# A change to a kernel

A Trainium2 kernel in Tile. Each change is traced through the code before it is run; then its result is given, and at the end why.

## The inputs

From the reference program:

~~~python
D_MODEL = 1024
BATCH = 1
SEQ = 512
DEPTH = 1
RET_HEADS = 8
RET_DK = 64
RET_DV = 128
DN_HEADS = 8
DN_DK = 128
DN_DV = 128
CHUNK = 128
SHORT_CONV = 4
FFN_CONV = 3
D_FF = 2816
ROPE_BASE = 10000.0
EPS = 1e-6
GN_EPS = 1e-5
RET_QK = RET_HEADS * RET_DK
RET_V = RET_HEADS * RET_DV
DN_QK = DN_HEADS * DN_DK
DN_V = DN_HEADS * DN_DV
SPLITS = (RET_QK, RET_QK, RET_V, RET_V, DN_QK, DN_QK, DN_V, DN_V, DN_HEADS, DN_HEADS, D_MODEL, D_MODEL)
D_IN = sum(SPLITS)
DN_CONV_CH = 2 * DN_QK + DN_V
kernel_name = "retention_gated_deltanet_convffn_hybrid"
_drawn_inputs = setup_inputs
def setup_inputs(seed: int = 0) -> dict:
    key = jax.random.key(seed)
    ks = jax.random.split(key, 20)
    f32 = jnp.float32
    nrm = lambda k, shape, s: jax.random.normal(k, shape, f32) * s
    dt = jnp.exp(jax.random.uniform(ks[6], (DEPTH, DN_HEADS), f32, np.log(1e-3), np.log(1e-1)))
    return {
        "x": jax.random.normal(ks[0], (BATCH, SEQ, D_MODEL), f32),
        "g_mix": 1.0 + nrm(ks[1], (DEPTH, D_MODEL), 0.05),
        "w_in": nrm(ks[2], (DEPTH, D_MODEL, D_IN), D_MODEL ** -0.5),
        "ret_norm_g": 1.0 + nrm(ks[3], (DEPTH, RET_V), 0.05),
        "dn_conv_w": nrm(ks[4], (DEPTH, SHORT_CONV, DN_CONV_CH), SHORT_CONV ** -0.5),
        "dn_a_log": jnp.log(jax.random.uniform(ks[5], (DEPTH, DN_HEADS), f32, 1.0, 16.0)),
        "dn_dt_bias": dt + jnp.log(-jnp.expm1(-dt)),
        "dn_norm_g": 1.0 + nrm(ks[7], (DEPTH, DN_DV), 0.05),
        "w_ret_br": nrm(ks[8], (DEPTH, RET_V, D_MODEL), RET_V ** -0.5),
        "w_dn_br": nrm(ks[9], (DEPTH, DN_V, D_MODEL), DN_V ** -0.5),
        "w_o": nrm(ks[10], (DEPTH, D_MODEL, D_MODEL), D_MODEL ** -0.5),
        "g_ffn": 1.0 + nrm(ks[11], (DEPTH, D_MODEL), 0.05),
        "w_up": nrm(ks[12], (DEPTH, D_MODEL, 2 * D_FF), D_MODEL ** -0.5),
        "ffn_conv_w": nrm(ks[13], (DEPTH, FFN_CONV, 2 * D_FF), FFN_CONV ** -0.5),
        "ffn_conv_b": nrm(ks[14], (DEPTH, 2 * D_FF), 0.01),
        "w_down": nrm(ks[15], (DEPTH, D_FF, D_MODEL), D_FF ** -0.5),
        "g_final": 1.0 + nrm(ks[16], (D_MODEL,), 0.05),
    }
def setup_inputs(seed=0):
    import zlib
    import numpy as np
    out = dict(_drawn_inputs(seed))
    spreads = {}
    factors = {'ret_norm_g': 3.634, 'dn_norm_g': 3.374, 'ffn_conv_b': 8.0}
    for name, (base, spread) in spreads.items():
        noise = np.random.default_rng([zlib.crc32(name.encode()), seed]).standard_normal(out[name].shape)
        drawn = base * np.exp(spread * noise) if base else spread * noise
        out[name] = __import__('jax').numpy.asarray(drawn.astype(out[name].dtype))
    for name, factor in factors.items():
        out[name] = (out[name] * factor).astype(out[name].dtype)
    return out
~~~

## The kernel

This version passes the check below.

~~~python
import heapq
from contextlib import ExitStack
import numpy as np
import concourse.bacc as bacc
import concourse.bass as bass
import concourse.tile as tile
from concourse import bass_utils, mybir
F32 = mybir.dt.float32
F32R = mybir.dt.float32r
AF = mybir.ActivationFunctionType
ALU = mybir.AluOpType
PSUM = bass.MemoryType.PSUM
DRAM = bass.MemoryType.DRAM
P = 128
T = 512
D = 1024
NT = T // P
KT = D // P
H = 8
RDK = 64
DFF = 2816
NF = DFF // P
EPS = 1e-6
GN_EPS = 1e-5
DK_SCALE = 128 ** -0.5
RQ, RK, RV, RG, DQ, DK_, DV_, DZ, DB, GR, GD = (
    0, 512, 1024, 2048, 3072, 4096, 5120, 6144, 7168, 7184, 8208)
P_CW, P_RG, P_DG, P_FW, P_FB, P_BA, P_GM, P_GF, P_N = 0, 96, 104, 105, 237, 281, 409, 417, 425
C_ID, C_U, C_QD, C_VD, C_GC, C_RC, C_RS, C_N = 0, 128, 256, 768, 776, 780, 1036, 1292
def weight_blocks():
    b = []
    for h in range(H):
        b += [("c", "w_in", o + h * P) for o in (DK_, DQ, DV_)]
    for o in (RQ, RK, RV, RV + 512):
        b += [("r", "w_in", 2 * i, o) for i in range(4)]
    b += [("c", "w_in", DZ + c * P) for c in range(8)]
    b += [("c", "w_in", RG + c * P) for c in range(8)]
    for c in range(8):
        b += [("c", "w_in", GD + c * P), ("c", "w_in", GR + c * P),
              ("c", "w_dn_br", c * P), ("c", "w_ret_br", c * P)]
    for o in (0, 512):
        b += [("r", "w_o", 2 * i, o) for i in range(4)]
    for j in range(NF):
        b += [("c", "w_up", j * P), ("c", "w_up", DFF + j * P)]
    for o in (0, 512):
        b += [("r", "w_down", 2 * i, o) for i in range(NF // 2)]
    return b
BLOCKS = weight_blocks()
class Order:
    HOP = 0.2
    def __init__(self):
        self.clock = 0.0
        self.free = {}
        self.tasks = []
        self.n = 0
        self.now = None
        self.done = None
    def issue(self, engine, us):
        at = self.clock if self.now is None else self.now
        self.done = self.free[engine] = max(self.free.get(engine, 0.0), at) + us
    def product(self, us):
        self.clock += us
        self.done = self.clock
    def spawn(self, gen, after=0.0):
        self.n += 1
        heapq.heappush(self.tasks, ((self.clock if self.now is None else self.now) + after, self.n, gen))
    def poll(self):
        while self.tasks and self.tasks[0][0] <= self.clock:
            at, _, gen = heapq.heappop(self.tasks)
            self.now, self.done = at, None
            try:
                more = next(gen) or 0.0
                at = (at if self.done is None else self.done + self.HOP) + more
                self.n += 1
                heapq.heappush(self.tasks, (at, self.n, gen))
            except StopIteration:
                pass
            self.now = None
    def hold(self, cond):
        while not cond():
            self.clock = max(self.clock, self.tasks[0][0])
            self.poll()
class Engine:
    def __init__(self, order, name, engine, cost):
        self.order, self.name, self.engine, self.cost = order, name, engine, cost
    def __getattr__(self, op):
        f = getattr(self.engine, op)
        def call(out, *args, **kw):
            n = 1
            for d in out.shape[1:]:
                n *= d
            self.order.issue(self.name, self.cost(n) + (0.09 if "accum_out" in kw else 0.0))
            return f(out, *args, **kw)
        return call
class Products:
    def __init__(self, order, engine):
        self.order, self.engine = order, engine
    def matmul(self, out, lhsT, rhs, start, stop):
        m = max(lhsT.shape[-1], out.shape[-1])
        if lhsT.dtype == F32R:
            self.order.product(max(256, out.shape[-1]) / 2400)
        else:
            self.order.product(max(2 * m, 4 * out.shape[-1], 64) / 2400)
        self.engine.matmul(out, lhsT, rhs, start=start, stop=stop)
    def transpose(self, out, in_, identity):
        self.order.product(0.108)
        self.engine.transpose(out, in_, identity)
def body(nc, tc, ctx, io):
    sp = nc.sync
    order = Order()
    spawn, poll, hold = order.spawn, order.poll, order.hold
    vec = Engine(order, "vec", nc.vector, lambda n: 0.08 + 0.00104 * n)
    act = Engine(order, "act", nc.scalar, lambda n: 0.12 + 0.00085 * n)
    pool = Engine(order, "pool", nc.gpsimd, lambda n: 0.3 + 0.001 * n)
    pe = Products(order, nc.tensor)
    const = ctx.enter_context(tc.tile_pool(name="const", bufs=1))
    heap = ctx.enter_context(tc.tile_pool(name="heap", bufs=1))
    wp = ctx.enter_context(tc.tile_pool(name="wp", bufs=1))
    mini = ctx.enter_context(tc.tile_pool(name="mini", bufs=1))
    psp = ctx.enter_context(tc.tile_pool(name="psp", bufs=8, space=PSUM))
    dram = ctx.enter_context(tc.tile_pool(name="dram", bufs=1, space=DRAM))
    mix = ExitStack()
    small = mix.enter_context(tc.tile_pool(name="small", bufs=1))
    late = []
    HEAP, HEAP2, RAWB, WB = 62, 20, 3, 4
    def S(name, dt=F32):
        return heap.tile([P, T], dt, name=name, tag="s", bufs=HEAP)
    def S2(name, dt=F32):
        return late[0].tile([P, T], dt, name=name, tag="s2", bufs=HEAP2)
    def s4(name, n=4, bufs=16):
        return mini.tile([P, n], F32, name=name, tag=f"n{n}", bufs=bufs)
    def PS(name):
        return psp.tile([P, T], F32, name=name, tag="ps")
    def v3(ap, n=4):
        return ap.rearrange("p (n f) -> p n f", n=n)
    def bc(ap, f=P):
        return ap.unsqueeze(2).to_broadcast([ap.shape[0], ap.shape[1], f])
    def ck(n, f=P):
        return slice(n * f, (n + 1) * f)
    raws, ready = {}, {}
    def fetch(i):
        if i < len(BLOCKS) and i not in raws:
            raws[i] = wp.tile([P, D], F32, name="wraw", tag="wraw", bufs=RAWB)
            sp.dma_start(raws[i], io["w"][i])
    def weights(i):
        raw = raws[i]
        hi = wp.tile([P, D], F32R, name="whi", tag="whi", bufs=WB)
        act.copy(hi, raw)
        yield
        lo = wp.tile([P, D], F32R, name="wlo", tag="wlo", bufs=WB)
        vec.tensor_tensor(lo, raw, hi.bitcast(F32), ALU.subtract)
        ready[i] = (hi, lo)
    cursor = [0]
    def take(kind):
        i = cursor[0]
        cursor[0] += 1
        assert BLOCKS[i][0] == kind
        if i + WB - 1 < len(BLOCKS):
            spawn(weights(i + WB - 1))
        fetch(i + WB)
        hold(lambda: i in ready)
        hi, lo = ready.pop(i)
        n = 8 if kind == "c" else 2
        return v3(hi, n), v3(lo, n)
    def mm3(ps, whi, wlo, xhi, xlo, start, stop):
        pe.matmul(ps, whi, xhi, start=start, stop=False)
        pe.matmul(ps, whi, xlo, start=False, stop=False)
        pe.matmul(ps, wlo, xhi, start=False, stop=stop)
    def dense_c(x, name):
        whi, wlo = take("c")
        ps = PS(name)
        for k in range(KT):
            mm3(ps, whi[:, k], wlo[:, k], x[0][k], x[1][k], k == 0, k == KT - 1)
            poll()
        return ps
    def dense_r(pss, x, k0=0, nb=4, last=KT, done=None):
        for i in range(nb):
            whi, wlo = take("r")
            hold(lambda: x[1][k0 + 2 * i + 1] is not None)
            for t in range(NT):
                for kk in range(2):
                    k = k0 + 2 * i + kk
                    mm3(pss[t], x[0][k][:, ck(t)], x[1][k][:, ck(t)], whi[:, kk], wlo[:, kk],
                        k == 0, k == last - 1)
                    poll()
                if done and i == nb - 1:
                    spawn(done(t))
    cst = const.tile([P, 256], F32, name="cst")
    cst2 = small.tile([P, C_N - 256], F32, name="cst2")
    prm = const.tile([P, P_N], F32, name="prm")
    ident = cst[:, C_ID:C_ID + P]
    umask = cst[:, C_U:C_U + P]
    ones = const.tile([P, P], F32, name="ones")
    vec.memset(ones, 1.0)
    mhalf = const.tile([P, 4], F32, name="mhalf")
    vec.memset(mhalf, -0.5)
    def rsqrt(out, ms):
        pool.tensor_tensor(out, ms, mhalf[:, :out.shape[1]], ALU.pow)
    def load_rows(src, n, S=S):
        g = [S(f"{n}{i}") for i in range(2)]
        for i in range(2):
            sp.dma_start(g[i], src[ck(i, T)].partition_broadcast(P))
        return g
    def row_scale(ssq, out):
        r = s4("rs", 1)
        vec.scalar_tensor_tensor(r, ssq[:, :1], EPS, ssq[:, 1:], ALU.add, ALU.add)
        yield
        rsqrt(out, r)
    def half_ssq(ssq, i, half, junk):
        if i == 0:
            act.activation(junk, half, AF.Square, scale=1.0 / 32.0, accum_out=ssq[:, i:i + 1])
        else:
            vec.scalar_tensor_tensor(junk, half, 1.0 / 1024.0, half, ALU.mult, ALU.mult, accum_out=ssq[:, i:i + 1])
    def split(dst_hi, dst_lo, src, scale=None):
        if scale is None:
            act.copy(dst_hi, src)
            yield
            vec.tensor_tensor(dst_lo, src, dst_hi.bitcast(F32), ALU.subtract)
        else:
            act.activation(dst_hi, src, AF.Identity, scale=scale)
            yield
            vec.scalar_tensor_tensor(dst_lo, src, scale, dst_hi.bitcast(F32), ALU.mult, ALU.subtract)
    def transpose4(src, name):
        pt = PS(name)
        for n in range(NT):
            pe.transpose(pt[:, ck(n)], src[:, ck(n)], ident)
        return pt
    xv = io["x"].rearrange("(t p) d -> t p d", p=P)
    x_in = [[S(f"x{t}{i}") for i in range(2)] for t in range(NT)]
    for t in range(NT):
        for i in range(2):
            sp.dma_start(x_in[t][i], xv[t, :, ck(i, T)])
        if t == 0:
            sp.dma_start(cst, io["cst"][:, :256])
        if t == 1:
            sp.dma_start(prm, io["prm"])
            fetch(0)
    for i in range(1, WB):
        fetch(i)
    alog = const.tile([P, H], F32, name="alog")
    sp.dma_start(alog, io["dn_a_log"].partition_broadcast(P))
    dtb = const.tile([P, H], F32, name="dtb")
    sp.dma_start(dtb, io["dn_dt_bias"].partition_broadcast(P))
    sp.dma_start(cst2, io["cst"][:, 256:])
    xs_all = [None] * NT
    def norm_in(t):
        xs = [S(f"xs{t}{i}") for i in range(2)]
        ssq = s4("ssqx", 2)
        for i in range(2):
            half_ssq(ssq, i, x_in[t][i], xs[i])
        yield
        rr = s4("rr", 1)
        yield from row_scale(ssq, rr)
        yield
        for i in range(2):
            vec.tensor_scalar(xs[i], x_in[t][i], rr, None, ALU.mult)
        xs_all[t] = xs
    for t in range(NT):
        spawn(norm_in(t), 3.6 + 1.5 * t)
    ba_hi = const.tile([P, 8 * 16], F32R, name="ba_hi")
    ba_lo = const.tile([P, 8 * 16], F32R, name="ba_lo")
    spawn(split(ba_hi, ba_lo, prm[:, P_BA:P_BA + P]), 7.5)
    ba_hi, ba_lo = v3(ba_hi, 8), v3(ba_lo, 8)
    for i in range(WB - 1):
        spawn(weights(i), 9.0 + 1.5 * i)
    uhi = [S(f"uhi{k}", F32R) for k in range(KT)]
    ulo = [S(f"ulo{k}", F32R) for k in range(KT)]
    u = (uhi, ulo)
    pba = PS("pba")
    for hf in range(2):
        hold(lambda: xs_all[2 * hf] and xs_all[2 * hf + 1])
        pts = []
        for k2 in range(KT // 2):
            pt = PS("pt")
            for kk in range(2):
                k = 2 * k2 + kk
                for t in range(2):
                    pe.transpose(pt[:, ck(2 * kk + t)], xs_all[2 * hf + t][k // 4][:, ck(k % 4)], ident)
                spawn(split(uhi[k][:, ck(hf, 256)], ulo[k][:, ck(hf, 256)], pt[:, ck(kk, 256)],
                            prm[:, P_GM + k:P_GM + k + 1]))
                poll()
    hold(lambda: not order.tasks)
    for hf in range(2):
        for k in range(KT):
            c = ck(hf, 256)
            mm3(pba[:16, c], ba_hi[:, k], ba_lo[:, k], uhi[k][:, c], ulo[k][:, c], k == 0, k == KT - 1)
    def t48(name):
        return const.tile([P, NT, H], F32, name=name)
    def hn(name):
        return const.tile([P, H, NT], F32, name=name)
    def flat(a):
        return a.rearrange("p h n -> p (h n)")
    beta, G, eG, egl, ekd = hn("beta"), hn("G"), hn("eG"), hn("egl"), hn("ekd")
    g_dram = dram.tile([32, P], F32, name="g_dram")
    e_dram = dram.tile([32, P], F32, name="e_dram")
    have = set()
    def decays(pba):
        ba_c = const.tile([16, T], F32, name="ba_c")
        act.copy(ba_c, pba[:16])
        yield
        pbt = PS("pbt")
        for t in range(NT):
            pe.transpose(pbt[:, ck(t, 16)], ba_c[:, ck(t)], ident[:16, :16])
        ba = const.tile([P, NT, 16], F32, name="ba")
        e = const.tile([P, NT, 16], F32, name="e")
        ea = const.tile([P, H], F32, name="ea")
        yield
        act.activation(ea, alog, AF.Exp)
        vec.tensor_copy(ba, pbt[:, :64].rearrange("p (t c) -> p t c", c=16))
        vec.tensor_tensor(ba[:, :, 8:], ba[:, :, 8:], dtb.unsqueeze(1).to_broadcast([P, NT, H]), ALU.add)
        vec.scalar_tensor_tensor(e, ba, -1.0, ba, ALU.mult, ALU.min)
        yield
        act.activation(e, e, AF.Exp)
        yield
        z, z2, pl = t48("z"), t48("z2"), t48("pl")
        ec = e[:, :, 8:]
        vec.tensor_scalar(z, ec, 2.0, None, ALU.add)
        vec.reciprocal(z, z)
        vec.tensor_tensor(z, z, ec, ALU.mult)
        vec.tensor_tensor(z2, z, z, ALU.mult)
        vec.tensor_scalar(pl, z2, 2.0 / 17.0, 2.0 / 15.0, ALU.mult, ALU.add)
        for m in (13, 11, 9, 7, 5, 3, 1):
            vec.tensor_tensor(pl, pl, z2, ALU.mult)
            vec.tensor_scalar(pl, pl, 2.0 / m, None, ALU.add)
        vec.tensor_tensor(pl, pl, z, ALU.mult)
        vec.scalar_tensor_tensor(pl, ba[:, :, 8:], 0.0, pl, ALU.max, ALU.add)
        gneg = hn("gneg")
        vec.scalar_tensor_tensor(gneg.rearrange("p h n -> p n h"), pl, -1.0,
                                 ea.unsqueeze(1).to_broadcast([P, NT, H]), ALU.mult, ALU.mult)
        num, den = t48("num"), t48("den")
        vec.scalar_tensor_tensor(num, ba[:, :, :8], 0.0, e[:, :, :8], ALU.is_ge, ALU.max)
        vec.tensor_scalar(den, e[:, :, :8], 1.0, None, ALU.add)
        vec.reciprocal(den, den)
        vec.tensor_tensor(beta.rearrange("p h n -> p n h"), num, den, ALU.mult)
        yield 1.0
        pg = PS("pg")
        pe.matmul(pg[:, :32], umask, flat(gneg), start=True, stop=True)
        pe.matmul(pg[:, 32:64], ones, flat(gneg), start=True, stop=True)
        yield
        gl = hn("gl")
        vec.tensor_copy(flat(G), pg[:, :32])
        vec.tensor_copy(flat(gl), pg[:, 32:64])
        vec.tensor_tensor(ekd, gl, G, ALU.subtract)
        yield
        act.activation(eG, G, AF.Exp)
        act.activation(egl, gl, AF.Exp)
        act.activation(ekd, ekd, AF.Exp)
        yield
        pgt = PS("pgt")
        pe.transpose(pgt[:32, :P], flat(G), ident)
        pe.transpose(pgt[:32, P:2 * P], flat(eG), ident)
        yield
        gt = const.tile([32, 2 * P], F32, name="gt")
        vec.tensor_copy(gt, pgt[:32, :2 * P])
        sp.dma_start(g_dram, gt[:, :P])
        sp.dma_start(e_dram, gt[:, P:])
        have.add("G")
    em, egb = {}, {}
    def row_of(d, h):
        return d[4 * h:4 * h + 4, :].rearrange("n f -> (n f)").partition_broadcast(P)
    def decay_tiles(hs):
        while "G" not in have:
            yield 0.3
        for h in hs:
            spawn(decay_tile(h))
            yield 0.7
    def decay_tile(h):
        gb = S(f"gb{h}")
        sp.dma_start(gb, row_of(g_dram, h))
        yield 5.0 if h < GH else 2.6
        for n in range(NT):
            vec.tensor_scalar(gb[:, ck(n)], gb[:, ck(n)], G[:, h, n:n + 1], None, ALU.subtract)
        vec.scalar_tensor_tensor(gb, gb, -1.0, gb, ALU.mult, ALU.min)
        yield
        act.activation(gb, gb, AF.Exp)
        em[h] = gb
    def conv_silu(ps, ci, name):
        w = prm[:, P_CW + 4 * ci:P_CW + 4 * ci + 4]
        acc = S(name)
        act.activation(acc, ps, AF.Identity, scale=w[:, 3:4])
        yield
        for j in (2, 1, 0):
            s = 3 - j
            vec.scalar_tensor_tensor(acc[:, s:], ps[:, :T - s], w[:, j:j + 1], acc[:, s:], ALU.mult, ALU.add)
        yield
        act.activation(acc, acc, AF.Silu)
        yield
        return acc
    GH = 4
    NS = GH * NT
    NP = 4 * NS
    tts = [small.tile([P, NT, P], F32, name=f"tt{i}") for i in range(GH)]
    tas = [small.tile([P, NT, 64], F32, name=f"ta{i}") for i in range(GH)]
    for tl in tts + tas:
        pool.memset(tl, 0.0)
    a_dram = [dram.tile([4, GH, NT, 32, 32], F32, name=f"a_dram{g}") for g in range(2)]
    x_dram = [dram.tile([4, GH, NT, 32, 32], F32, name=f"x_dram{g}") for g in range(2)]
    R32 = [ck(b, 32) for b in range(4)]
    heads = [dict(h=h, got=set()) for h in range(H)]
    def k_front(hd, ps):
        h = hd["h"]
        kT = hd["kT"] = yield from conv_silu(ps, 8 + h, f"k{h}")
        pkk = PS("pkk")
        for n in range(NT):
            pe.matmul(pkk[:, ck(n)], kT[:, ck(n)], kT[:, ck(n)], start=True, stop=True)
        yield
        A = hd["A"] = S(f"A{h}")
        ssk = s4("ssk")
        for n in range(NT):
            vec.scalar_tensor_tensor(A[:, ck(n)], pkk[:, ck(n)], 1.0, ident, ALU.mult, ALU.mult,
                                     accum_out=ssk[:, n:n + 1])
        vec.tensor_scalar(ssk, ssk, EPS, None, ALU.add)
        rk = s4("rk")
        yield
        rsqrt(rk, ssk)
        yield
        while h not in em:
            yield 0.3
        c1, c2, s = (mini.tile([P, 4], F32, name=n, tag=n, bufs=10) for n in ("c1", "c2", "sr"))
        vec.tensor_tensor(c1, beta[:, h], rk, ALU.mult)
        vec.tensor_tensor(s, c1, rk, ALU.mult)
        vec.scalar_tensor_tensor(c2, s, -1.0, eG[:, h], ALU.mult, ALU.mult)
        for n in range(NT):
            vec.scalar_tensor_tensor(A[:, ck(n)], pkk[:, ck(n)], s[:, n:n + 1], em[h][:, ck(n)], ALU.mult, ALU.mult)
        yield
        pool.affine_select(v3(em[h]), v3(em[h]), [[0, NT], [1, P]], ALU.is_ge, 0.0, base=0, channel_multiplier=-1)
        hd["c1"], hd["c2"] = c1, c2
        yield
        for b in range(4):
            sp.dma_start(a_dram[h // GH][b, h % GH].rearrange("n i j -> i n j"), v3(A)[R32[b], :, R32[b]])
        hd["got"].add("k")
    def q_front(hd, ps):
        h = hd["h"]
        gb = S(f"egb{h}")
        sp.dma_start(gb, row_of(e_dram, h))
        qT = hd["qT"] = yield from conv_silu(ps, h, f"q{h}")
        pqt = transpose4(qT, "pqt")
        yield
        ssq = s4("ssqq")
        junk = S("junk")
        for n in range(NT):
            act.activation(junk[:, ck(n)], pqt[:, ck(n)], AF.Square, accum_out=ssq[:, n:n + 1])
        yield
        vec.tensor_scalar(ssq, ssq, EPS, None, ALU.add)
        rq = s4("rq")
        yield
        rsqrt(rq, ssq)
        yield
        rqs = hd["rqs"] = mini.tile([P, 4], F32, name="rqs", tag="rqs", bufs=10)
        vec.tensor_scalar(rqs, rq, DK_SCALE, None, ALU.mult)
        while "k" not in hd["got"]:
            yield 0.3
        pqk = PS("pqk")
        for n in range(NT):
            pe.matmul(pqk[:, ck(n)], hd["kT"][:, ck(n)], qT[:, ck(n)], start=True, stop=True)
        yield
        hd["attn"] = em.pop(h)
        vec.tensor_tensor(hd["attn"], pqk, hd["attn"], ALU.mult)
        vec.tensor_tensor(qT, qT, gb, ALU.mult)
        hd["got"].add("q")
    def v_front(hd, ps):
        vT = yield from conv_silu(ps, 16 + hd["h"], f"v{hd['h']}")
        while "k" not in hd["got"]:
            yield 0.3
        pvt = transpose4(vT, "pvt")
        yield
        hd["vtok"] = S(f"vtok{hd['h']}")
        vec.tensor_tensor(v3(hd["vtok"]), v3(pvt), bc(hd["c1"]), ALU.mult)
        hd["got"].add("v")
    def solve(g):
        group = heads[g * GH:(g + 1) * GH]
        while not all("k" in hd["got"] for hd in group):
            yield 0.3
        while g > 0 and not all("o" in hd["got"] for hd in heads[(g - 1) * GH:g * GH]):
            yield 0.3
        sa = [heap.tile([P, 32, 16], F32, name=f"sa{i}", tag="s", bufs=HEAP) for i in range(2)]
        adv = a_dram[g].rearrange("b h n i j -> (b h n) i j")
        for i in range(2):
            sp.dma_start(sa[i][:NP], adv[:, :, ck(i, 16)])
        xx = small.tile([P, 32, 32], F32, name="xx", tag="xx", bufs=1)
        tmp = small.tile([P, 32, 32], F32, name="xtmp", tag="xtmp", bufs=1)
        pool.memset(xx[:NP], 0.0)
        pool.memset(xx.rearrange("p a b -> p (a b)")[:NP, ::33], 1.0)
        yield 6.0
        for j in range(31):
            shp = [NP, j + 1, 31 - j]
            a = sa[j // 16][:NP, j + 1:, j % 16].unsqueeze(1).to_broadcast(shp)
            tv, xv_ = tmp[:NP, :j + 1, j + 1:], xx[:NP, :j + 1, j + 1:]
            vec.tensor_tensor(tv, a, xx[:NP, :j + 1, j:j + 1].to_broadcast(shp), ALU.mult)
            vec.tensor_tensor(xv_, xv_, tv, ALU.subtract)
            yield
        sp.dma_start(x_dram[g].rearrange("b h n i j -> (b h n) (i j)"), xx[:NP].rearrange("p a b -> p (a b)"))
        for i, hd in enumerate(group):
            for b in range(4):
                sp.dma_start(tts[i][R32[b], :, R32[b]], x_dram[g][b, i].rearrange("n j i -> j n i"))
        yield 6.5
        for i, hd in enumerate(group):
            spawn(solve_up(hd, i), i * 1.0)
    def solve_up(hd, i):
        tt, ta, A = tts[i], tas[i], v3(hd["A"])
        R = R32
        for b, c in ((0, 0), (1, 1), (2, 0)):
            vec.transpose(ta[R[b], :, ck(c, 32)], tt[R[b], :, R[b]])
        pm, pn = PS("pm0"), PS("pn0")
        for n in range(NT):
            c = ck(n, 32)
            pe.matmul(pm[:32, c], A[R[1], n, R[0]], tt[R[1], n, R[1]], start=True, stop=True)
            pe.matmul(pn[:32, c], A[R[3], n, R[2]], tt[R[3], n, R[3]], start=True, stop=True)
        yield
        m1 = S("m1")
        vec.tensor_scalar(m1[R[0], :128], pm[:32, :128], -1.0, None, ALU.mult)
        vec.tensor_scalar(m1[R[2], :128], pn[:32, :128], -1.0, None, ALU.mult)
        yield
        pm, pn = PS("pm1"), PS("pn1")
        for n in range(NT):
            c = ck(n, 32)
            pe.matmul(pm[:32, c], ta[R[0], n, :32], m1[R[0], c], start=True, stop=True)
            pe.matmul(pn[:32, c], ta[R[2], n, :32], m1[R[2], c], start=True, stop=True)
            pe.matmul(pm[:32, ck(8 + n, 32)], m1[R[0], c], ta[R[0], n, :32], start=True, stop=True)
        yield
        act.copy(tt[R[0], :, R[1]], v3(pm[:32, :128]))
        act.copy(tt[R[2], :, R[3]], v3(pn[:32, :128]))
        act.copy(ta[R[1], :, :32], v3(pm[:32, 256:384]))
        yield
        pm = PS("pm2")
        for n in range(NT):
            pe.matmul(pm[:64, ck(n, 64)], A[64:, n, :64], tt[64:, n, 64:], start=True, stop=True)
        pkt = transpose4(hd["kT"], "pkt")
        yield
        vec.tensor_scalar(m1[:64, 128:384], pm[:64, :256], -1.0, None, ALU.mult)
        hd["ktok"] = S(f"ktok{hd['h']}")
        vec.tensor_tensor(v3(hd["ktok"]), v3(pkt), bc(ekd[:, hd["h"]]), ALU.mult)
        yield
        pm = PS("pm3")
        for n in range(NT):
            pe.matmul(pm[:64, ck(n, 64)], ta[:64, n], m1[:64, 128 + n * 64:192 + n * 64], start=True, stop=True)
        yield
        act.copy(tt[:64, :, 64:], v3(pm[:64, :256]))
        while not {"q", "v"} <= hd["got"]:
            yield 0.3
        yield
        yield from scan(hd, i)
    doT = {}
    def scan(hd, i):
        h = hd["h"]
        o = S(f"o{h}")
        ssqo = s4("ssqo")
        st = None
        for n in range(NT):
            c = ck(n)
            ps = v3(PS("psc"))
            R = hd["vtok"][:, c]
            if n > 0:
                pe.matmul(ps[:, 0], hd["kT"][:, c], st, start=True, stop=True)
                yield
                R = small.tile([P, P], F32, name="R", tag="R", bufs=5)
                vec.scalar_tensor_tensor(R, ps[:, 0], hd["c2"][:, n:n + 1], hd["vtok"][:, c], ALU.mult, ALU.add)
                yield
            pe.matmul(ps[:, 1], tts[i][:, n], R, start=True, stop=True)
            yield
            vn = small.tile([P, P], F32, name="vn", tag="vn", bufs=5)
            act.copy(vn, ps[:, 1])
            yield
            if n < NT - 1:
                pe.matmul(ps[:, 3], hd["ktok"][:, c], vn, start=True, stop=True)
            if n > 0:
                pe.matmul(ps[:, 2], hd["qT"][:, c], st, start=True, stop=False)
            pe.matmul(ps[:, 2], hd["attn"][:, c], vn, start=(n == 0), stop=True)
            yield
            if n < NT - 1:
                sn = small.tile([P, P], F32, name="Sn", tag="Sn", bufs=8)
                if n == 0:
                    vec.tensor_copy(sn, ps[:, 3])
                else:
                    vec.scalar_tensor_tensor(sn, st, egl[:, h, n:n + 1], ps[:, 3], ALU.mult, ALU.add)
                st = sn
            act.activation(o[:, c], ps[:, 2], AF.Identity, scale=hd["rqs"][:, n:n + 1])
            spawn(scan_ssq(o[:, c], ssqo[:, n:n + 1]), 0.4)
            yield
        yield 0.8
        ms = s4("mso")
        vec.tensor_scalar(ms, ssqo, 1.0 / P, EPS, ALU.mult, ALU.add)
        r = s4("ro")
        yield
        rsqrt(r, ms)
        yield
        vec.tensor_tensor(v3(o), v3(o), bc(r), ALU.mult)
        hd["got"].add("o")
        yield
        pt = transpose4(o, "pot")
        yield
        d = S(f"doT{h}")
        act.activation(d, pt, AF.Identity, scale=prm[:, P_DG:P_DG + 1])
        doT[h] = d
    def scan_ssq(o, ssq):
        junk = small.tile([P, P], F32, name="junk", tag="junk", bufs=2)
        act.activation(junk, o, AF.Square, accum_out=ssq)
        yield
    rc = cst2[:, C_RC - 256:C_RC].rearrange("p (t c) -> p t c", t=NT)
    rs = cst2[:, C_RS - 256:C_RS].rearrange("p (t c) -> p t c", t=NT)
    qdec = cst2[:, C_QD - 256:C_QD - 256 + T]
    vdec = cst2[:, C_VD - 256:C_VD - 248]
    gch = cst2[:, C_GC - 256:C_GC - 252]
    rqT, rkT, krot = [None] * NT, [None] * NT, [None] * NT
    rv = [[None, None] for _ in range(NT)]
    def rotary(ps, t, name):
        def hv(a):
            return a.rearrange("p (h c) -> p h c", c=64)
        x, y = S(name), S("roty")
        v, yv = hv(ps), hv(y)
        vec.tensor_tensor(hv(x), v, rc[:, t].unsqueeze(1).to_broadcast([P, 8, 64]), ALU.mult)
        vec.tensor_tensor(yv[:, :, :32], v[:, :, 32:], rs[:, t, :32].unsqueeze(1).to_broadcast([P, 8, 32]), ALU.mult)
        vec.tensor_tensor(yv[:, :, 32:], v[:, :, :32], rs[:, t, 32:].unsqueeze(1).to_broadcast([P, 8, 32]), ALU.mult)
        vec.tensor_tensor(x, x, y, ALU.add)
        return x
    def rq_front(pss):
        def done(t):
            x = rotary(pss[t], t, "qrot")
            yield
            pt = transpose4(x, "prqT")
            yield
            q = S(f"rqT{t}")
            vec.tensor_tensor(q, pt, qdec, ALU.mult)
            rqT[t] = v3(q)
        return done
    def rk_front(pss):
        def done(t):
            x = rotary(pss[t], t, f"krot{t}")
            yield
            pt = transpose4(x, "prkT")
            yield
            k = S(f"rkT{t}")
            act.copy(k, pt)
            rkT[t], krot[t] = v3(k), v3(x)
        return done
    def rv_front(c):
        def of(pss):
            def done(t):
                v = S(f"rv{t}{c}")
                vec.tensor_tensor(v3(v), v3(pss[t]), bc(vdec[:, 4 * c:4 * c + 4]), ALU.mult)
                rv[t][c] = v
                yield
            return done
        return of
    roT = {}
    states = {}
    def ret_scores(h):
        hp, e = divmod(h, 2)
        r = ck(e, 64)
        ps = PS("prs")
        for n in range(NT):
            pe.matmul(ps[:, ck(n)], rkT[n][r, hp], rqT[n][r, hp], start=True, stop=True)
        yield
        sT = S("sT")
        vec.tensor_tensor(v3(sT), v3(ps), umask.unsqueeze(1).to_broadcast([P, NT, P]), ALU.mult)
        return sT
    def ret_state(hp):
        sts = states[hp] = [None]
        for n in range(NT - 1):
            vv = rv[n][hp // 2][:, slice((2 * hp % 4) * P, (2 * hp % 4 + 2) * P)]
            pk = PS("pkv")
            pe.matmul(pk[:, :256], krot[n][:, hp], vv, start=True, stop=True)
            yield
            st = small.tile([P, P], F32, name="rS", tag="rS", bufs=7)
            for e in range(2):
                r = ck(e, 64)
                if n == 0:
                    vec.tensor_copy(st[r], pk[r, ck(e)])
                else:
                    vec.tensor_tensor(st[r], pk[r, ck(e)], sts[n][r], ALU.add)
            yield
            act.activation(st, st, AF.Identity, scale=gch[:, hp:hp + 1])
            sts.append(st)
            yield
    def ret_out(h, sT):
        hp, e = divmod(h, 2)
        r = ck(e, 64)
        po = PS("pro")
        st6 = small.tile([P, NT, 6], F32, name="st6", tag="st6", bufs=4)
        mv = small.tile([P, NT, 2], F32, name="mv", tag="mv", bufs=4)
        for n in range(NT):
            vv = rv[n][hp // 2][:, ck(h % 4)]
            pe.matmul(po[:, ck(n)], sT[:, ck(n)], vv, start=True, stop=(n == 0))
            if n > 0:
                pe.matmul(po[:, ck(n)], rqT[n][r, hp], states[hp][n][r], start=False, stop=True)
        yield
        for n in range(NT):
            vec.bn_stats(st6[:, n], po[:, ck(n)])
        for n in range(NT):
            vec.bn_aggr(mv[:, n], st6[:, n])
        rr, var = s4("rgn"), s4("rvar")
        vec.tensor_scalar(var, mv[:, :, 1], GN_EPS, None, ALU.add)
        yield
        rsqrt(rr, var)
        yield
        ro = S("ro")
        for n in range(NT):
            vec.tensor_scalar(ro[:, ck(n)], po[:, ck(n)], mv[:, n, 0:1], rr[:, n:n + 1], ALU.subtract, ALU.mult)
        yield
        pt = transpose4(ro, "proT")
        yield
        d = S(f"roT{h}")
        act.activation(d, pt, AF.Identity, scale=prm[:, P_RG + h:P_RG + h + 1])
        roT[h] = d
    def ret_back():
        while any(a is None for a in (*rqT, *rkT, *(b for a in rv for b in a))):
            yield 0.3
        for hp in range(4):
            sTs = []
            for h in (2 * hp, 2 * hp + 1):
                sTs.append((yield from ret_scores(h)))
            yield from ret_state(hp)
            for h in (2 * hp, 2 * hp + 1):
                spawn(ret_out(h, sTs[h % 2]))
                yield 2.0
            yield 1.0
    spawn(decays(pba))
    spawn(decay_tiles(range(GH)))
    for h, hd in enumerate(heads):
        if h == GH - 1:
            spawn(decay_tiles(range(GH, H)))
        for f, n in ((k_front, "pk"), (q_front, "pq"), (v_front, "pv")):
            ps = dense_c(u, n)
            spawn(f(hd, ps))
        if h % GH == GH - 1:
            spawn(solve(h // GH))
    for front in (rq_front, rk_front, rv_front(0), rv_front(1)):
        pss = [PS("pr") for _ in range(NT)]
        dense_r(pss, u, done=front(pss))
    spawn(ret_back())
    dd, rr_ = ([None] * 8, [None] * 8), ([None] * 8, [None] * 8)
    def gate_out(ps, c, src, x, name):
        sz = S("sz")
        act.activation(sz, ps, AF.Silu)
        while c not in src:
            yield 0.3
        yield
        vec.tensor_tensor(sz, sz, src.pop(c), ALU.mult)
        hi, lo = S(f"{name}h{c}", F32R), S(f"{name}l{c}", F32R)
        yield
        yield from split(hi, lo, sz)
        x[0][c], x[1][c] = hi, lo
    for src, x, name in ((doT, dd, "dd"), (roT, rr_, "rr")):
        for c in range(8):
            spawn(gate_out(dense_c(u, "pz"), c, src, x, name))
    hold(lambda: not order.tasks)
    mix.close()
    late.append(ctx.enter_context(tc.tile_pool(name="heap2", bufs=1, reuse_waits="tile")))
    m = ([None] * 8, [None] * 8)
    def merge(c, sgs, pys):
        for sg, py in zip(sgs, pys):
            vec.tensor_tensor(sg, sg, py, ALU.mult)
        vec.tensor_tensor(sgs[0], sgs[0], sgs[1], ALU.add)
        hi, lo = S2(f"mh{c}", F32R), S2(f"ml{c}", F32R)
        yield
        yield from split(hi, lo, sgs[0])
        m[0][c], m[1][c] = hi, lo
    def sigmoid(sg, ps):
        act.activation(sg, ps, AF.Sigmoid)
        yield
    for c in range(8):
        sgs, pys = [], []
        for _ in range(2):
            ps = dense_c(u, "pgate")
            sg = S2("sg")
            spawn(sigmoid(sg, ps))
            sgs.append(sg)
        for x in (dd, rr_):
            pys.append(dense_c(x, "py"))
        spawn(merge(c, sgs, pys))
    hold(lambda: not order.tasks)
    h1 = [[S(f"h1_{t}{i}") for i in range(2)] for t in range(NT)]
    for t in range(NT):
        for i in range(2):
            sp.dma_start(h1[t][i], xv[t, :, ck(i, T)])
    u2hi = [S(f"u2hi{k}", F32R) for k in range(KT)]
    u2lo = [S(f"u2lo{k}", F32R) for k in range(KT)]
    ssqs = [s4("ssq1", 2) for _ in range(NT)]
    def o_done(pss, i):
        def done(t):
            vec.tensor_tensor(h1[t][i], pss[t], h1[t][i], ALU.add)
            yield
            junk = S("junk")
            half_ssq(ssqs[t], i, h1[t][i], junk)
            if i == 0:
                return
            yield
            rr = s4("rr", 1)
            yield from row_scale(ssqs[t], rr)
            yield
            for i2 in range(2):
                xs = S("hs")
                vec.tensor_scalar(xs, h1[t][i2], rr, None, ALU.mult)
                spawn(u2_out(t, i2, xs), 0.6 * (i2 + 1))
        return done
    u2n = [0]
    def u2_out(t, k4, xs):
        pt = transpose4(xs, "pt")
        yield
        for kk in range(4):
            k = 4 * k4 + kk
            spawn(u2_split(t, k, pt[:, ck(kk)]))
    def u2_split(t, k, ps):
        yield from split(u2hi[k][:, ck(t)], u2lo[k][:, ck(t)], ps, prm[:, P_GF + k:P_GF + k + 1])
        u2n[0] += 1
    for i in range(2):
        pss = [PS("po") for _ in range(NT)]
        dense_r(pss, m, done=o_done(pss, i))
    hold(lambda: u2n[0] == NT * KT)
    u2 = (u2hi, u2lo)
    def ffn_conv(ps, ci):
        w = prm[:, P_FW + 3 * ci:P_FW + 3 * ci + 3]
        acc = S2("acc")
        act.activation(acc, ps, AF.Identity, scale=w[:, 2:3], bias=prm[:, P_FB + ci:P_FB + ci + 1])
        yield
        for j in (1, 0):
            s = 2 - j
            vec.scalar_tensor_tensor(acc[:, s:], ps[:, :T - s], w[:, j:j + 1], acc[:, s:], ALU.mult, ALU.add)
        yield
        return acc
    aa = ([None] * NF, [None] * NF)
    gate = {}
    def ffn_a(j, ps):
        a = yield from ffn_conv(ps, j)
        act.activation(a, a, AF.Silu)
        gate[j] = a
        yield
    def ffn_b(j, ps):
        b = yield from ffn_conv(ps, NF + j)
        while j not in gate:
            yield 0.3
        vec.tensor_tensor(b, gate.pop(j), b, ALU.mult)
        SA = S if j < 15 else S2
        hi, lo = SA(f"ah{j}", F32R), SA(f"al{j}", F32R)
        yield
        yield from split(hi, lo, b)
        aa[0][j], aa[1][j] = hi, lo
    for j in range(NF):
        spawn(ffn_a(j, dense_c(u2, "pa")))
        spawn(ffn_b(j, dense_c(u2, "pb")))
    hold(lambda: aa[1][NF - 3] is not None)
    gfin = load_rows(io["g_final"], "gfin")
    ov = io["out"].rearrange("(t p) d -> t p d", p=P)
    ssqf = [s4("ssqf", 2) for _ in range(NT)]
    def f_done(pss, i):
        def done(t):
            vec.tensor_tensor(h1[t][i], pss[t], h1[t][i], ALU.add)
            yield
            junk = S("junk")
            half_ssq(ssqf[t], i, h1[t][i], junk)
            if i == 0:
                return
            yield
            rr = s4("rr", 1)
            yield from row_scale(ssqf[t], rr)
            yield
            for k in range(2):
                xs = S("os")
                vec.scalar_tensor_tensor(xs, h1[t][k], rr, gfin[k], ALU.mult, ALU.mult)
                sp.dma_start(ov[t, :, ck(k, T)], xs)
        return done
    for i in range(2):
        pss = [PS("pd") for _ in range(NT)]
        dense_r(pss, aa, 0, NF // 2, NF, f_done(pss, i))
    hold(lambda: not order.tasks)
def constants():
    f8 = np.float64
    idx = np.arange(P, dtype=f8)
    c = np.zeros((P, C_N), np.float32)
    c[:, C_ID:C_ID + P] = np.eye(P)
    c[:, C_U:C_U + P] = idx[:, None] <= idx[None, :]
    gamma = 1.0 - 2.0 ** (-5.0 - np.arange(H, dtype=f8))
    qd = gamma[:, None] ** (idx[None, :] + 1.0) * RDK ** -0.5
    for hp in range(4):
        for e in range(2):
            c[64 * e:64 * e + 64, C_QD + hp * P:C_QD + (hp + 1) * P] = qd[2 * hp + e]
            c[64 * e:64 * e + 64, C_GC + hp] = gamma[2 * hp + e] ** P
    c[:, C_VD:C_VD + H] = gamma[None, :] ** -(idx[:, None] + 1.0)
    inv = (np.float32(10000.0) ** (-np.arange(0, RDK, 2, dtype=np.float32) / np.float32(RDK))).astype(np.float32)
    ang = (np.arange(T, dtype=np.float32)[:, None] * inv[None, :]).astype(f8)
    cos = np.concatenate([np.cos(ang)] * 2, 1).reshape(NT, P, RDK).transpose(1, 0, 2)
    sin = np.concatenate([-np.sin(ang), np.sin(ang)], 1).reshape(NT, P, RDK).transpose(1, 0, 2)
    c[:, C_RC:C_RC + 256] = cos.reshape(P, 256)
    c[:, C_RS:C_RS + 256] = sin.reshape(P, 256)
    return c
def pack_weights(ws):
    w = np.empty((len(BLOCKS), P, D), np.float32)
    for i, b in enumerate(BLOCKS):
        if b[0] == "c":
            m = ws[b[1]][:, b[2]:b[2] + P].reshape(KT, P, P)
        else:
            m = ws[b[1]][b[2] * P:(b[2] + 2) * P, b[3]:b[3] + 512].reshape(2, P, 512)
        w[i] = m.transpose(1, 0, 2).reshape(P, D)
    return w
def pack_params(g_mix, g_ffn, dn_conv_w, ret_norm_g, dn_norm_g, ffn_conv_w, ffn_conv_b, w_in):
    p = np.empty((P, P_N), np.float32)
    p[:, P_GM:P_GM + 8] = g_mix.reshape(KT, P).T
    p[:, P_GF:P_GF + 8] = g_ffn.reshape(KT, P).T
    p[:, P_CW:P_CW + 96] = dn_conv_w.T.reshape(24, P, 4).transpose(1, 0, 2).reshape(P, 96)
    p[:, P_RG:P_RG + 8] = ret_norm_g.reshape(8, P).T
    p[:, P_DG] = dn_norm_g
    p[:, P_FW:P_FW + 132] = ffn_conv_w.T.reshape(44, P, 3).transpose(1, 0, 2).reshape(P, 132)
    p[:, P_FB:P_FB + 44] = ffn_conv_b.reshape(44, P).T
    p[:, P_BA:P_BA + P] = w_in[:, DB:DB + 16].reshape(KT, P, 16).transpose(1, 0, 2).reshape(P, P)
    return p
def kernel(**inputs):
    a = {k: np.asarray(v) for k, v in inputs.items()}
    ws = {k: a[k][0] for k in ("w_in", "w_dn_br", "w_ret_br", "w_o", "w_up", "w_down")}
    arrays = {
        "x": np.ascontiguousarray(a["x"][0]),
        "w": pack_weights(ws),
        "prm": pack_params(a["g_mix"][0], a["g_ffn"][0], a["dn_conv_w"][0], a["ret_norm_g"][0], a["dn_norm_g"][0],
                           a["ffn_conv_w"][0], a["ffn_conv_b"][0], ws["w_in"]),
        "cst": constants(),
        "g_final": np.ascontiguousarray(a["g_final"]),
        "dn_a_log": np.ascontiguousarray(a["dn_a_log"][0]),
        "dn_dt_bias": np.ascontiguousarray(a["dn_dt_bias"][0]),
    }
    nc = bacc.Bacc("TRN2", target_bir_lowering=False, num_devices=1, dynamic_dma_scratch_size=64)
    io = {k: nc.dram_tensor(k, v.shape, F32, kind="ExternalInput").ap() for k, v in arrays.items()}
    io["out"] = nc.dram_tensor("out", (T, D), F32, kind="ExternalOutput").ap()
    with tile.TileContext(nc) as tc:
        with ExitStack() as ctx:
            et = mybir.EngineType
            ctx.enter_context(tc.manual_schedule(engines={et.PE, et.Activation, et.DVE, et.Pool}))
            body(nc, tc, ctx, io)
    r = bass_utils.run_bass_kernel_spmd(nc, [arrays], core_ids=[0])
    return r.results[0]["out"].reshape(1, T, D)
~~~

## The check

Each version is built for the chip and then run in the instruction-level simulator with its race detector on. The run must end, and the outputs must be finite and agree with the reference within bounds. A version can fail by a data race, a semaphore race, a deadlock, NaN or inf, wrong values, a read of memory that it has not written, or a refusal by the build. The simulator fills memory that was never written with NaN and refuses most reads of bytes that still belong to an earlier tile. Tile gives a tile its slot at its first write; tiles of one tag take their slots in the order in which the code first writes them, while other ready work may be reordered; a deadlock over slots is found when the kernel is built.

## Change 1, to the kernel above

~~~diff
--- before.py
+++ after.py
@@ -80,16 +80,22 @@
         while not cond():
             self.clock = max(self.clock, self.tasks[0][0])
             self.poll()
+TABLES = (AF.Exp, AF.Silu, AF.Sigmoid)
 class Engine:
     def __init__(self, order, name, engine, cost):
         self.order, self.name, self.engine, self.cost = order, name, engine, cost
+        self.table = None
     def __getattr__(self, op):
         f = getattr(self.engine, op)
         def call(out, *args, **kw):
             n = 1
             for d in out.shape[1:]:
                 n *= d
-            self.order.issue(self.name, self.cost(n) + (0.09 if "accum_out" in kw else 0.0))
+            us = self.cost(n) + (0.09 if "accum_out" in kw else 0.0)
+            if len(args) > 1 and args[1] in TABLES and args[1] != self.table:
+                self.table = args[1]
+                us += 1.3
+            self.order.issue(self.name, us)
             return f(out, *args, **kw)
         return call
 class Products:
@@ -138,6 +144,7 @@
     def ck(n, f=P):
         return slice(n * f, (n + 1) * f)
     raws, ready = {}, {}
+    PW = 0.6
     def fetch(i):
         if i < len(BLOCKS) and i not in raws:
             raws[i] = wp.tile([P, D], F32, name="wraw", tag="wraw", bufs=RAWB)
@@ -400,6 +407,7 @@
     def k_front(hd, ps):
         h = hd["h"]
         kT = hd["kT"] = yield from conv_silu(ps, 8 + h, f"k{h}")
+        yield PW
         pkk = PS("pkk")
         for n in range(NT):
             pe.matmul(pkk[:, ck(n)], kT[:, ck(n)], kT[:, ck(n)], start=True, stop=True)
@@ -434,6 +442,7 @@
         gb = S(f"egb{h}")
         sp.dma_start(gb, row_of(e_dram, h))
         qT = hd["qT"] = yield from conv_silu(ps, h, f"q{h}")
+        yield PW
         pqt = transpose4(qT, "pqt")
         yield
         ssq = s4("ssqq")
@@ -462,6 +471,7 @@
         vT = yield from conv_silu(ps, 16 + hd["h"], f"v{hd['h']}")
         while "k" not in hd["got"]:
             yield 0.3
+        yield PW
         pvt = transpose4(vT, "pvt")
         yield
         hd["vtok"] = S(f"vtok{hd['h']}")
@@ -510,7 +520,7 @@
         m1 = S("m1")
         vec.tensor_scalar(m1[R[0], :128], pm[:32, :128], -1.0, None, ALU.mult)
         vec.tensor_scalar(m1[R[2], :128], pn[:32, :128], -1.0, None, ALU.mult)
-        yield
+        yield PW
         pm, pn = PS("pm1"), PS("pn1")
         for n in range(NT):
             c = ck(n, 32)
@@ -521,7 +531,7 @@
         act.copy(tt[R[0], :, R[1]], v3(pm[:32, :128]))
         act.copy(tt[R[2], :, R[3]], v3(pn[:32, :128]))
         act.copy(ta[R[1], :, :32], v3(pm[:32, 256:384]))
-        yield
+        yield 0.3
         pm = PS("pm2")
         for n in range(NT):
             pe.matmul(pm[:64, ck(n, 64)], A[64:, n, :64], tt[64:, n, 64:], start=True, stop=True)
@@ -530,7 +540,7 @@
         vec.tensor_scalar(m1[:64, 128:384], pm[:64, :256], -1.0, None, ALU.mult)
         hd["ktok"] = S(f"ktok{hd['h']}")
         vec.tensor_tensor(v3(hd["ktok"]), v3(pkt), bc(ekd[:, hd["h"]]), ALU.mult)
-        yield
+        yield 0.3
         pm = PS("pm3")
         for n in range(NT):
             pe.matmul(pm[:64, ck(n, 64)], ta[:64, n], m1[:64, 128 + n * 64:192 + n * 64], start=True, stop=True)
@@ -538,7 +548,7 @@
         act.copy(tt[:64, :, 64:], v3(pm[:64, :256]))
         while not {"q", "v"} <= hd["got"]:
             yield 0.3
-        yield
+        yield 0.3
         yield from scan(hd, i)
     doT = {}
     def scan(hd, i):
@@ -586,7 +596,7 @@
         yield
         vec.tensor_tensor(v3(o), v3(o), bc(r), ALU.mult)
         hd["got"].add("o")
-        yield
+        yield PW
         pt = transpose4(o, "pot")
         yield
         d = S(f"doT{h}")
@@ -616,7 +626,7 @@
     def rq_front(pss):
         def done(t):
             x = rotary(pss[t], t, "qrot")
-            yield
+            yield PW
             pt = transpose4(x, "prqT")
             yield
             q = S(f"rqT{t}")
@@ -626,7 +636,7 @@
     def rk_front(pss):
         def done(t):
             x = rotary(pss[t], t, f"krot{t}")
-            yield
+            yield PW
             pt = transpose4(x, "prkT")
             yield
             k = S(f"rkT{t}")
@@ -696,7 +706,7 @@
         ro = S("ro")
         for n in range(NT):
             vec.tensor_scalar(ro[:, ck(n)], po[:, ck(n)], mv[:, n, 0:1], rr[:, n:n + 1], ALU.subtract, ALU.mult)
-        yield
+        yield PW
         pt = transpose4(ro, "proT")
         yield
         d = S(f"roT{h}")
~~~

### Trace

1. Hunks, in diff order.
   - `TABLES` and `Engine.call`: the modelled cost of an activation gains 1.3 µs when its function is Exp, Silu or Sigmoid and differs from the last such one. No operand changes.
   - `PW = 0.6`: a local of `body`.
   - `k_front`, `q_front`, `v_front`: `yield PW` before `pkk`, `pqt`, `pvt` (tag `ps`, 8 banks).
   - `solve_up`: longer yields before `pm1`, `pm2`, `pm3` and `scan`; touches `tt`, `ta`, `m1`.
   - `scan`, `rq_front`, `rk_front`, `ret_out`: `yield PW` before the transposes `pot`, `prqT`, `prkT`, `proT`.

2. What the model controls. Under `manual_schedule` the code emits in the order of the `Order` heap, so a changed cost changes the program order itself. No yield is a semaphore. A consumer whose emission is guarded only by modelled time can therefore move ahead of its producer.

3. Is the new test legal Python? `act.activation(out, in, func)` gives `args[1] = func`. For vector calls `args[1]` is an operand or a number, and `memset` and `transpose` have one arg, so `len(args) > 1` skips them. How operands compare with an enum is not printed; nothing visible makes it true. `self.table` is set in `__init__`. Closed.

4. Which reads lack an explicit guard? `k_front` waits with `while h not in em`, `decay_tiles` with `while "G" not in have`, and `solve` on `got`. The group 0 to 1 reuse of `tts` waits on "o". `scan_ssq` is spawned at now+0.4, while `ms` comes after at least the activation's end +0.2+0.8, so its order holds. `q_front` begins with `sp.dma_start(gb, row_of(e_dram, h))` and has no wait on "G". The writer is the end of `decays`: `sp.dma_start(e_dram, gt[:, P:])`. Does that still come first for head 0?

5. Timeline common to both versions, taking 0 at `spawn(decays(pba))`. All tasks were drained and `pba` then added 48 × 0.107 = 5.1 µs, so Act and Vector are free. One `mm3` in `dense_c` is 3 × 512/2400 = 0.64, followed by a poll.
   - Poll at 0.64: `decays` copies `ba_c`, Act to 0.555, next 0.755. `weights(3)` copies, Act to 1.545, next 1.745.
   - Poll at 1.28: four transposes, clock 1.712, `decays` next 1.912.
   - Poll at 2.352: `weights(3)` takes Vector to 2.890. `decays` issues `ea` (Act to 2.039 before, 3.339 now) and three vector ops to 3.297; next 3.497.
   - Poll at 3.632: Exp of `e` starts at 3.497 in both, ends 3.671; next 3.871.
   - Poll at 4.272: 26 vector ops of 0.1133 end at 6.816; `yield 1.0` makes the next event 8.016.
   - Dense "pk" ends at 5.552. `k_front(0)` and `weights(4)` are spawned there.
   - Poll at 6.192: Identity for k0 ends at 6.107; the `weights(4)` copy takes Act to 7.097.
   - Poll at 6.832: three convolution ops occupy Vector from 6.816 to 8.647; `k_front` next 8.847.
   - Poll at 7.472: the `weights(4)` subtraction takes Vector to 9.792.
   - Poll at 8.112: the two `pg` matmuls move the clock to 8.325; `decays` next 8.525.
   - Poll at 8.965: `decays` issues three vector ops from 9.792 to 10.132; next 10.332. `k_front` issues Silu at 8.847.

6. Before the change: Silu ends at 9.402, so `k_front` is next at 9.602. At the poll of 9.605 the `pkk` products move the clock to 10.458. `decays@10.332` then runs its three Exps to 10.774, next 10.974. After the next `mm3` the clock is 11.098 and `pgt` moves it to 11.314; `decays` is next at 11.514. The last poll of dense "pq" is at 11.954 and runs that step, writing `g_dram` and `e_dram`. `q_front(0)` is spawned at 11.954. The write precedes the read by less than half a microsecond of model time, which agrees with the passing code.

7. After the change: that Silu is a table change from Exp, so Act is busy until 8.847 + 0.555 + 1.3 = 10.702 and `k_front` is next at 10.902. Polls at 9.605 and 10.245 find neither `decays` nor `k_front` due. The eighth poll of dense "pq" is at 10.885, before 10.902, so no `pkk` time enters the clock. It runs `decays@10.332`: Exp of `eG` switches back, so the three Exps end at 10.702 + 1.3 + 0.442 = 12.444, next 12.644. The `pgt` transposes come only then, and the `e_dram` write one event later still.

8. Dense "pq" thus ends at 10.885 and `spawn(q_front)` carries that time. The first poll of dense "pv", at 11.525, pops it and emits the DMA from `row_of(e_dram, 0)`. `decays` stands at 12.644 and has not even computed the transpose into `pgt`. Could a hold push the clock first? `take` for "pv" needs block 2, readied before the drain, so `hold(lambda: i in ready)` does not advance anything. The read of `e_dram` is emitted before any write to it.

9. Consequence. `e_dram` is a DRAM tile with a single write in the whole program, now after this read. No dependency can make the read wait for a later write, since dependencies follow the order of tracing. The read reaches a tile with no slot and no data. Data of this kind would be NaN in `gb`, and `vec.tensor_tensor(qT, qT, gb, ALU.mult)` would carry it on, but the unwritten read comes first.

10. Remaining places. Later `q_front` calls follow `have.add("G")` by a full dense product. The `PW` yields only lengthen the lives of `ps` and `s` tiles. During group 1 the `s` tag carries 16 for `u`, 4 `doT`, up to 20 fronts and 12 or more rotary tiles, close to 62; a slot deadlock there is possible but not shown. The `solve_up` delays leave producers emitted before consumers within one generator.

11. Weighing. The heap result for head 0 is deterministic: the read is placed at 10.885 and the producer no earlier than 12.644, a margin of about 1.8 µs that small cost errors would not close. This outranks the possible slot pressure. The forecast is a failure by a read of `e_dram` before it was ever written.

Verdict before the run: it reads memory that it has not written, or goes out of bounds (chance of passing: 6 in 100).

### Result

The version produced NaN or inf.

~~~text
NonfiniteError: e_dram_318 has 65536 nan elements, 100%
~~~

## Trying a fix

Steps 7 to 9 found this fault: `e_dram_318` is `e_dram`, and 65536 is the 512 elements of `row_of(e_dram, 0)` broadcast to 128 partitions. The read needs the same `have` guard that `decay_tiles` has, because only modelled time orders it after `decays`.

~~~diff
--- before.py
+++ after.py
@@ -440,4 +440,6 @@
     def q_front(hd, ps):
         h = hd["h"]
+        while "G" not in have:
+            yield 0.3
         gb = S(f"egb{h}")
         sp.dma_start(gb, row_of(e_dram, h))
~~~

`have.add("G")` follows both DRAM writes, so every `e_dram` read is now traced after its data and depends on it. Only head 0 should spin, for a few microseconds of model time. Its `pq` bank stays taken meanwhile, beside about four others of eight, which fits. `decays` waits on nothing from `q_front`. The remaining risk is the pressure on the 62 slots of tag `s`, or on the `mini` tiles, which the first failure could have hidden. Chance of passing: 82 in 100.

The patched version passed the check.

The pass confirms that the guard closes the read before the write and that slots suffice for the patched version; it was not run on a chip. The patch cures the fault and keeps every hunk of the change. It gives up an overlap: head 0's convolution and its load wait in model time for `have.add("G")`, which the convolution itself does not need. No hunk was tested alone. The fear that the first failure could have hidden slot pressure was wrong for the version without the guard: a deadlock over slots is found at the build, and that version was built and reached the run. Only the patched order was still open.

## Why change 1 failed

Dependencies are recorded in the order of tracing, so a read traced before its write has no earlier write to wait for. That the unwritten bytes are NaN is the checker's rule.

In the unchanged kernel only timing protected these lines: the write step was due at 11.514 and emitted by the last poll at 11.954, just before `q_front(0)` was spawned.

On a chip (not run) the failing program would load stale DRAM bytes into `gb` and spoil `qT`, so it would be harmed.

The trace in hindsight. The forecast was right about the cause. The checker reported the read through its NaN contents. Steps 7 and 8 decided it. Recounted: 10.702, 12.444, 12.644, eight "pq" polls ending at 10.885, and 26 vector ops ending at 6.816 all hold.

The message names `e_dram_318` and counts elements in it, so the read had an address. Step 9 was right that the run would stop at the unwritten read, before `qT` is spoiled: the message names `e_dram`, the source of that read. Only the kind in the verdict was wrong: the result is NaN or inf.

Step 10's 20 fronts and 12 rotary tiles are an estimate, not a count. Both the failing version and the patched one were built, so neither has a deadlock over slots. Step 10 is also false in that the `PW` yields lengthen the lives of `ps` tiles: each stands after its generator's last read of one `ps` tile and before its next `PS` call, so it directly lengthens the lives of `s` tiles, not of `ps` tiles. Nor is that all they do, since by step 2 a changed delay also changes the program order.

To carry over. When a change alters modelled costs or delays in a generator that emits instructions by model time, check each read of a tile that another task writes, in DRAM or on the chip, for something other than modelled time that puts its write first in the emitted order: a flag, a hold, or a spawn after the write. A margin in the old timeline, here 0.44 of model time, is not such a guard.
